# A change to a kernel

A Trainium2 kernel in raw Bass. Each change is traced through the code before it is run; then its result is given, and at the end why.

## The inputs

From the reference program:

~~~python
D_MODEL = 1024
BATCH = 1
SEQ = 512
DEPTH = 2
F_WIDTH = D_MODEL
F_GROUP_DIM = 128
F_GROUPS = F_WIDTH // F_GROUP_DIM
RET_HEADS = 4
RET_DK = D_MODEL // RET_HEADS
RET_DV = D_MODEL // RET_HEADS
RET_QK = RET_HEADS * RET_DK
RET_V = RET_HEADS * RET_DV
CHUNK = 128
ROPE_BASE = 10000.0
DECAY_OFFSET_FWD = 0.0
DECAY_OFFSET_BWD = 0.5
D_FF = 2816
CONV_WIDTH = 3
N_MOD = 6
EPS = 1e-6
IN_SIZES = (F_WIDTH, RET_QK, RET_QK, RET_V, RET_V, D_MODEL, D_MODEL)
D_IN = F_WIDTH + 2 * RET_QK + 2 * RET_V + 2 * D_MODEL
DEPTH_2 = 1
CTX_LEN = 256
GRID_W = 64
N_MOD_2 = 9
M_HEADS = 4
M_HD = 128
M_W = M_HEADS * M_HD
CONV_W = 3
POOL_WINDOWS = (2, 4, 8, 16)
POOL_GROUPS = len(POOL_WINDOWS)
POOL_W = 512
POOL_GW = POOL_W // POOL_GROUPS
MIX_W = M_W + POOL_W
M_COLS = 3 * M_W + 4 * M_HEADS
IN_COLS = M_COLS + POOL_W
_drawn_inputs = setup_inputs
def setup_inputs(seed=0):
    out = dict(first_inputs(seed))
    for name, value in second_inputs(seed + 1).items():
        if name != "x":
            out[name + "_2"] = value
    return out
def setup_inputs(seed=0):
    import zlib
    import numpy as np
    out = dict(_drawn_inputs(seed))
    spreads = {}
    factors = {'norm1_g': 6.387,
     'norm2_g': 5.009,
     'conv_b': 5.343,
     'conv_b_2': 3.691,
     'i_bias_2': 8.0,
     'head_norm_2': 4.978}
    for name, (base, spread) in spreads.items():
        noise = np.random.default_rng([zlib.crc32(name.encode()), seed]).standard_normal(out[name].shape)
        drawn = base * np.exp(spread * noise) if base else spread * noise
        out[name] = __import__('jax').numpy.asarray(drawn.astype(out[name].dtype))
    for name, factor in factors.items():
        out[name] = (out[name] * factor).astype(out[name].dtype)
    return out
~~~

## The kernel

This version passes the check below. Parts that the changes do not touch are left out, as marked.

~~~python
from contextlib import ExitStack
import numpy as np
import concourse.bass as bass
from concourse import mybir
F32 = mybir.dt.float32
F32R = mybir.dt.float32r
ALU = mybir.AluOpType
ACT = mybir.ActivationFunctionType
S = 512
C = 256
D = 1024
DT = 8
FF = 2816
NH = 4
EPS = 1e-6
GATE_ROWS = 36
NS = 4
NW = 3
AHEAD = 2
NSLOT = 18
# ... lines 21 to 28 left out
MODS = [("ada", 0, v, t) for t in range(8) for v in (1, 0)] + \
# ... lines 30 to 37 left out
        self.upto = {}
class Signal:
    def __init__(self, name, sem, plan, step=1):
        self.name, self.sem, self.step, self.n = name, sem, step, 0
# ... lines 42 to 44 left out
    def up(self, *names):
        self.n += self.step
        for name in names:
            self.value[name] = self.n
        return self.step
    def at(self, name):
        return 1 if self.dry else self.value[name]
class Lane:
# ... lines 53 to 55 left out
    def wait_ge(self, signal, *name):
        value = signal.at(name)
        if self.passed.get(signal.name, 0) < value:
            self.passed[signal.name] = value
            self.e.wait_ge(signal.sem, value)
class Ring:
    def __init__(self, name, size, plan):
        self.size, self.n = size, 0
        self.freed = [None] * size
        self.place = {} if plan.dry else plan.places[name]
        plan.places[name] = self.place
    def wait(self, lane, i):
        if self.freed[i] is not None:
            signal, was = self.freed[i]
            lane.wait_ge(signal, *was)
    def hand(self, i, signal, *freed):
        self.freed[i] = (signal, freed)
    def take(self, lane, name, signal, *freed):
        i = self.n % self.size
        self.n += 1
        self.wait(lane, i)
# ... lines 77 to 82 stand in the diff
    def before(self, *name):
        return self.place[name][1] if name in self.place else None
class Walk:
    def __init__(self, load=None, work=None):
        self.load, self.work = load, work
        self.n, self.d, self.done = 16, 0, {("ada", 0, 0), ("ada", 0, 1)}
        self.whole = True
        self.behind = []
        self.pace, self.ticks = (1, 1), 0
    @staticmethod
    def vectors(m):
        which, l, v, t = MODS[m]
        return 2 if which == "mod" and v < 6 else 1
    def half_step(self):
# ... lines 97 to 104 left out
        if d == 1:
            self.n += 1
            which, l, v, t = MODS[m]
            if t == 7:
                self.done.add((which, l, v))
    def step(self):
        for _ in range(2 if self.d == 0 else 1):
            self.half_step()
# ... lines 113 to 115 left out
    def tick(self):
        if self.whole and self.n < len(MODS) and self.vectors(self.n) == 1:
            self.step()
        else:
            self.half_step()
        self.ticks += 1
        some, of = self.pace
        if self.ticks * some // of > (self.ticks - 1) * some // of:
            self.advance()
    def advance(self):
        if self.behind and next(self.behind[0], "over") == "over":
            self.behind.pop(0)
    def drain(self):
        while self.behind:
            self.advance()
def program(nc, ws, wm, xT, cT, params, cond, consts, sel_d, out, plan):
    dry, chunks, upto = plan.dry, plan.chunks, plan.upto
    signals = {}
    ctx = ExitStack()
    with ctx:
        def signal(name, step=1):
# ... lines 137 to 140 left out
        mm = signal("mm")
        whi, hi, ev, sq = (signal(n) for n in ("whi", "hi", "ev", "sq"))
        wlo, lo, dv, ssq, modv = (signal(n) for n in ("wlo", "lo", "dv", "ssq", "modv"))
# ... lines 144 to 147 left out
        par_in, cond_in, idn_in, dft_in, c_in, rope_in, sel_in, mask_in, stored = (
# ... lines 149 to 152 left out
        HH = sb("HH", [128, DT, S], F32R)
        HL = sb("HL", [128, DT, S], F32R)
        GH = sb("GH", [128, NSLOT, S], F32R)
        GL = sb("GL", [128, NSLOT, S], F32R)
# ... lines 157 to 163 left out
        MOD = sb("MOD", [128, 2, 48])
# ... lines 165 to 169 left out
        IDN = sb("IDN", [128, 128])
# ... lines 171 to 174 left out
        TAB = sb("TAB", [128, 2048])
        MASK = TAB[:, 0:896]
        ROPE = [TAB[:, 896:1408], TAB[:, 1408:1920]]
        SEL = TAB[0:GATE_ROWS, 0:1024]
# ... lines 179 to 186 left out
        GC = sb("GC", [128, 10, GATE_ROWS])
# ... lines 188 to 191 left out
        GT = sb("GT", [GATE_ROWS, 4, 768])
        T0, T1, T2, T3 = (GT[:, i, :] for i in range(4))
        DR = GT[0:2, 2, 0:S]
        UH, UL = GHf[:, 0:3072], GLf[:, 0:3072]
        PS = [ctx.enter_context(nc.psum_tensor(f"ps{i}", [128, S], F32)) for i in range(8)]
        STAT, DEN = PS[6], PS[7]
        banks = Ring("banks", 6, plan)
        sa = Ring("sa", 4, plan)
        sd = Ring("sd", 3, plan)
        sw = Ring("sw", 5, plan)
        sn = Ring("sn", 2, plan)
        def SA(*name):
            return SCR[:, sa.of(*name), :]
# ... lines 205 to 210 left out
        def bank(*name):
            return PS[banks.of(*name)]
        def par(name, i, n=1):
            return PAR[:, PCOLS[name] + i:PCOLS[name] + i + n]
        def slot(i, n=S):
            return GH[:, i, 0:n], GL[:, i, 0:n]
        def hx(k, n=S):
            return HH[:, k, 0:n], HL[:, k, 0:n]
        def hc(k):
            a = (k % 2) * 256
            return GH[:, 14 + k // 2, a:a + 256], GL[:, 14 + k // 2, a:a + 256]
# ... lines 222 to 277 left out
        def tensor(e):
            pe = Lane(e)
            cur = {"n": -1, "used": 8}
            def block(*specs):
                if cur["used"] + len(specs) > 8:
                    cur["n"] += 1
                    cur["used"] = 0
                    if dry:
                        chunks.append([])
                    pe.wait_ge(wlo, "w", cur["n"])
                if dry:
                    chunks[cur["n"]].extend(specs)
                a = cur["used"] * 128
                cur["used"] += len(specs)
                b = cur["used"] * 128
                return WH[:, cur["n"] % NW, a:b], WL[:, cur["n"] % NW, a:b]
            def close():
                cur["used"] = 8
            def mm3(o, wh, wl, mh, ml, start, stop):
                e.matmul(o, wh, mh, start=start, stop=False)
                e.matmul(o, wh, ml, start=False, stop=False)
                return e.matmul(o, wl, mh, start=False, stop=stop)
            def ended(inst, *names):
                inst.then_inc(mm.sem, mm.up(*names, ("w", cur["n"])))
                for name in names:
                    upto[name] = cur["n"]
            def done(inst, *names):
                inst.then_inc(mm.sem, mm.up(*names))
                for name in names:
                    upto[name] = cur["n"]
            def take_bank(name, freed_by, *freed):
                return PS[banks.take(pe, name, freed_by, *freed)]
            def lin(name, nk, spec, mov, o, ready=None, bg=True):
                for k in range(nk):
                    if ready:
                        pe.wait_ge(lo, *ready(k))
                    wh, wl = block(spec(k))
                    inst = mm3(o, wh, wl, *mov(k), k == 0, k == nk - 1)
                    if k == nk - 1:
                        ended(inst, name)
                    elif cur["used"] == 8:
                        ended(inst)
                if bg:
                    walk.tick()
# ... lines 322 to 364 left out
            def stat_free():
                if stat["free"]:
                    s, name = stat["free"]
                    pe.wait_ge(s, *name)
# ... lines 369 to 536 left out
                def up(c):
                    p = take_bank(("up", l, c), dv, "up", l, c)
                    lin(("up", l, c), 8, lambda k: ("ffn_up", l, k * 128, c * 128), hx, p[:, :])
# ... lines 540 to 597 left out
            def swiglu(who, f, half, n, mov, ready):
                for jj in range(11):
# ... lines 600 to 605 left out
                             [p0[:, 0:n], p1[:, 0:n]], ready)
                    else:
# ... lines 608 to 615 stand in the diff
                        lambda k: slot(k, n), p[:, 0:n], lambda k: ("shid", who, half, k))
            token_mix(0)
# ... lines 618 to 624 left out
            walk.drain()
# ... lines 626 to 630 left out
            walk.behind.append(x_norms())
            swiglu("c", 0, 1, C, hc, None)
# ... lines 633 to 648 stand in the diff
                for k in range(8):
                    wh, wl = block(("w_in2", 0, k * 128, h * 128))
                    mm3(px[:, :], wh, wl, *hx(k), k == 0, k == 7)
                    inst = mm3(pc[:, 0:C], wh, wl, *hc(k), k == 0, k == 7)
                    if k == 7:
                        ended(inst, ("ux", h), ("uc", h))
# ... lines 655 to 682 stand in the diff
                for c in range(4):
                    inst = mm3(pu[c][:, :], HH[:, k, c * 128:c * 128 + 128], HL[:, k, c * 128:c * 128 + 128], wh, wl, k == 0, k == 7)
                if k == 7:
# ... lines 686 to 729 stand in the diff
                if n < 2:
                    banks.wait(pe, 4 + n % 2)
                elif SCORE_OF[n - 2][0] == "qk":
                    pe.wait_ge(lo, *SCORE_OF[n - 2])
                else:
                    pe.wait_ge(dv, *SCORE_OF[n - 2], 1)
                return PS[4 + n % 2]
            def q_and_k(h, which, P):
                a0 = h * 768
                if which < 2:
                    qk_w["wk"] = block(("w_q" if which == 0 else "w_k", h, 0, 0))
                n, cols = (S, slice(a0 + 256, a0 + 768)) if which < 2 else (C, slice(a0, a0 + 256))
                ended(mm3(P[:, 0:n], *qk_w["wk"], UH[:, cols], UL[:, cols], True, True), ("qk", h, which))
            def scores(h, c):
                P = score_bank("sc", h, c)
                if c == 0:
                    pe.wait_ge(lo, "qk", h, 2)
                done(mm3(P[:, :], *keys(h, c), *slot(12), True, True), ("sc", h, c))
            def sums(h, c):
                if c == 0:
                    if h < 2:
                        for d in range(2):
                            banks.wait(pe, 2 * h + d)
# ... lines 753 to 783 left out
            def normalize(h, d):
                pe.wait_ge(dv, "dinv", h)
                stat_free()
                for t in range(4):
# ... lines 788 to 798 stand in the diff
                    scores(h, c + 1)
                    if c < 2 and h:
                        normalize(h - 1, c)
                    elif 2 <= c < 4 and more:
# ... lines 803 to 821 left out
            def early_tile(nn):
# ... lines 823 to 827 left out
                for k in (0, 1, 2, 4, 5, 6, 7):
                    pe.wait_ge(lo, *(("po", k - 4) if k > 3 else ("mix", k)))
                    wh, wl = block(("w_out2", 0, k * 128, nn * 128))
# ... lines 831 to 841 left out
            for nn in range(4):
                pe.wait_ge(lo, "mix", 3)
                wh, wl = block(("w_out2", 0, 3 * 128, nn * 128))
# ... lines 845 to 862 left out
        def scalar(e):
            act = Lane(e)
            at = {"w": 0}
            def weights(name=None, ahead=AHEAD):
                want = -1 if name is None else upto.get(name, -1)
                while at["w"] <= min(want + ahead, len(chunks) - 1):
                    i = at["w"]
                    src, wh, _ = low_stage(i)
                    act.wait_ge(landed[i % NS], "w", i)
                    if i >= NW:
                        act.wait_ge(mm, "w", i - NW)
                    e.activation(wh, src, ACT.Copy).then_inc(whi.sem, whi.up(("w", i)))
                    at["w"] += 1
# ... lines 876 to 887 left out
            def high(dst, src, *name, **more):
                e.activation(dst, src, ACT.Identity if "bias" in more else ACT.Copy, **more).then_inc(hi.sem, hi.up(name))
# ... lines 890 to 1055 left out
            def conv_ffn(l):
# ... lines 1057 to 1064 left out
                for half in range(2):
                    for jj in range(11):
# ... lines 1067 to 1070 left out
                        for c in (j0, 22 + j0):
# ... lines 1072 to 1076 left out
                            e.activation(T, bank("up", l, c)[:, :], ACT.Identity, scale=par("cw", (l * 3 + 1) * 44 + c),
                                         bias=par("cb", l * 44 + c)).then_inc(ev.sem, ev.up(("up", l, c)))
# ... lines 1079 to 1133 left out
            def swiglu(who, f, half, n, zt):
                for jj in range(11):
# ... lines 1136 to 1140 left out
                    e.activation(T, bank("sa", who, half, jj)[:, 0:n], ACT.Silu).then_inc(ev.sem, ev.up(("sa", who, half, jj)))
                    if not pair:
                        weights(("sb", who, half, jj))
                        walk.tick()
# ... lines 1145 to 1152 stand in the diff
                    act.wait_ge(mm, "sd", who, half, nn)
                    if half == 0:
                        if who == "c" and nn == 0:
                            act.wait_ge(modv, "m", len(MODS) - 1)
                        e.activation(zt(nn), bank("sd", who, 0, nn)[:, 0:n], ACT.Copy).then_inc(ev.sem, ev.up(("sd", who, 0, nn)))
                    else:
                        act.wait_ge(dv, "sd", who, 1, nn)
# ... lines 1160 to 1176 left out
            walk.drain()
            swiglu("x", 0, 0, S, zx)
            swiglu("x", 0, 1, S, zx)
            def x_norms():
                yield from ada_out(0, 0, S, xx, (1, 0))
                act.wait_ge(mm, "sb", "x", 1, 10)
                yield from ada_norm(1, 0, S, hx)
            walk.behind.append(x_norms())
            swiglu("c", 0, 1, C, zc)
            def context_norms():
# ... lines 1187 to 1202 stand in the diff
                    T = take((name, h), lo, "u", h, part)[:, 0:n]
                    act.wait_ge(mm, "uc", h)
                    e.activation(T, bank(name, h)[:, 0:n], ACT.Identity, scale=par("cw2", 4 + h),
# ... lines 1206 to 1249 stand in the diff
                e.activation(maximum(h, d), STAT[:, :], ACT.Copy).then_inc(ev.sem, ev.up(("mx", h, d)))
            def q_and_k(h, which, P):
                weights(("qk", h, which))
                act.wait_ge(mm, "qk", h, which)
# ... lines 1254 to 1263 left out
            def score_bank(*name):
                return PS[4 + SCORES[name] % 2]
            def exponents(h, c):
                for d in range(2):
# ... lines 1268 to 1270 left out
                    src = maximum(h, d)[:, a:b]
# ... lines 1272 to 1294 left out
            def denominators(h):
# ... lines 1296 to 1298 left out
                e.activation(DR, DEN[0:2, :], ACT.Abs).then_inc(ev.sem, ev.up(("den", h)))
            for i in range(2):
                sn.hand(i, lo, "u", NH - 1, 1)
            def normalize(h, d):
                act.wait_ge(mm, "nb", h, d)
                T = SCR[:, 5 + sn.take(act, ("dn", h, d), *((lo, "mix", h) if d == 0 else (dv, "hh", h))), :]
                e.activation(T, STAT[:, :], ACT.Copy).then_inc(ev.sem, ev.up(("nb", h, d)))
                if d:
                    act.wait_ge(dv, "hh", h)
                    act.wait_ge(mm, "ss", ("hn", h - 1) if h else ("an", 1, 1))
                    e.activation(SSQ[:, :], SN("dn", h, 0), ACT.Square).then_inc(sq.sem, sq.up(("hn", h)))
# ... lines 1310 to 1320 stand in the diff
                    exponents(h, c + 1)
                    weigh(h, c)
# ... lines 1323 to 1361 left out
        def vector(e):
            dve = Lane(e)
            at = {"w": 0}
            def weights(name=None, ahead=AHEAD):
                want = -1 if name is None else upto.get(name, -1)
                while at["w"] <= min(want + ahead, len(chunks) - 1):
                    i = at["w"]
                    src, wh, wl = low_stage(i)
                    dve.wait_ge(whi, "w", i)
                    e.tensor_tensor(wl, src, wh.bitcast(F32), ALU.subtract).then_inc(wlo.sem, wlo.up(("w", i)))
                    at["w"] += 1
            def mod_work(m, d):
                which, l, v, t = MODS[m]
# ... lines 1375 to 1377 left out
                if which == "ada":
                    dve.wait_ge(ev, "silu")
                    bias, res = par("adab", l * 48 + v * 8 + t), MOD[:, l, v * 8 + t:v * 8 + t + 1]
                else:
                    dve.wait_ge(ev, "cond", d)
                    bias, res = par("bmod", v * 16 + 2 * t + d), MOD2[:, v * 8 + t, d:d + 1]
# ... lines 1384 to 1398 left out
            def made(inst, *name):
                inst.then_inc(dv.sem, dv.up(name))
            def take(name, freed_by, *freed):
                return SCR[:, 4 + sd.take(dve, name, freed_by, *freed), :]
            def low(dst, src, high_part, *name):
                dve.wait_ge(hi, *name)
                e.tensor_tensor(dst, src, high_part.bitcast(F32), ALU.subtract).then_inc(lo.sem, lo.up(name))
            def low_of(dst, src, high_part, scalar, op, *name):
                dve.wait_ge(hi, *name)
                e.scalar_tensor_tensor(out=dst, in0=src, scalar=scalar, in1=high_part.bitcast(F32), op0=op,
                                       op1=ALU.subtract).then_inc(lo.sem, lo.up(name))
# ... lines 1410 to 1443 left out
            def token_mix(l):
# ... lines 1445 to 1539 left out
                def part_a(h):
                    for w in range(2):
# ... lines 1542 to 1546 left out
                        for half in range(2):
                            A = take(("ropeA", l, h, w, half), lo, "qk", l, h, w, half)
# ... lines 1549 to 1630 left out
            def conv_ffn(l):
# ... lines 1632 to 1643 left out
                for half in range(2):
                    for jj in range(11):
# ... lines 1646 to 1660 left out
                        A, B = SA("up", l, j0), SA("up", l, 22 + j0)
# ... lines 1662 to 1734 left out
            def swiglu(who, f, half, n, zt):
                for jj in range(11):
# ... lines 1737 to 1739 left out
                    if not pair:
                        weights(("sb", who, half, jj))
                        walk.tick()
                    T = SA("sa", who, half, jj)[:, 0:n]
                    dve.wait_ge(mm, "sb", who, half, jj)
# ... lines 1745 to 1752 stand in the diff
                    if half:
                        z = zt(nn)
                        dve.wait_ge(mm, "sd", who, 1, nn)
                        dve.wait_ge(ev, "sd", who, 0, nn)
                        made(e.tensor_tensor(z, bank("sd", who, 1, nn)[:, 0:n], z, ALU.add), "sd", who, 1, nn)
# ... lines 1758 to 1767 left out
            dve.wait_ge(par_in, "par")
# ... lines 1769 to 1776 left out
            walk.drain()
            swiglu("x", 0, 0, S, zx)
            swiglu("x", 0, 1, S, zx)
            def x_norms():
                yield from ada_out(0, 0, 0.5, S, zx, xx, (1, 0))
                yield from ada_norm(1, 0, S, xx, hx)
            walk.behind.append(x_norms())
            swiglu("c", 0, 1, C, zc)
# ... lines 1785 to 1813 stand in the diff
            for T, base in ((T0, 0), (T1, 64)):
                for p, c0, n in ((px, 256, S), (pc, 0, C)):
                    e.tensor_copy(T[0:32, c0:c0 + n], p[base:base + 32, 0:n])
                    inst = e.tensor_copy(T[32:36, c0:c0 + n],
                                         p[base + 32:base + 36, n - 1::-1] if n == S else p[base + 32:base + 36, C - 1::-1])
# ... lines 1819 to 1862 stand in the diff
                return SCR[:, sw.take(dve, name, freed_by, *freed), :]
            def q_and_k(h, which, P):
                weights(("qk", h, which))
                if which < 2:
                    n, dst = S, slot(12 + which)
                else:
                    n, dst = C, (UH[:, h * 768:h * 768 + 256], UL[:, h * 768:h * 768 + 256])
                if which:
                    low_of(dst[1], P[:, 0:n], dst[0], 128.0 ** -0.5, ALU.mult, "qk", h, which)
                else:
                    low(dst[1], P[:, 0:n], dst[0], "qk", h, which)
            def score_bank(*name):
                return PS[4 + SCORES[name] % 2]
            def exponents(h, c):
                for d in range(2):
# ... lines 1878 to 1880 left out
                    if c >= 2:
                        dd = slice(0, 128) if d == 0 else slice(n - 128, n)
                        dve.wait_ge(ev, "mx", h, d)
                        dve.wait_ge(dv, "gct")
                        dve.wait_ge(sel_in, "sel")
# ... lines 1886 to 1895 left out
            def denominators(h):
                dve.wait_ge(ev, "fc")
# ... lines 1898 to 1904 left out
            def normalize(h, d):
# ... lines 1906 to 1909 left out
                if d:
                    A = SN("dn", h, 0)
                    dve.wait_ge(dv, "nrm", h, 1)
                    made(e.tensor_tensor(A, A, T, ALU.add), "hh", h)
            def head_norm(h):
                A = SN("dn", h, 0)
                dve.wait_ge(mm, "bc", ("hn", h))
                dve.wait_ge(sq, "hn", h)
                made(e.scalar_tensor_tensor(out=A, in0=A, scalar=par("hn", h), in1=STAT[:, :], op0=ALU.mult, op1=ALU.mult), "hn1", h)
                dve.wait_ge(dv, "hn1", h)
# ... lines 1920 to 1928 stand in the diff
                    exponents(h, c + 1)
# ... lines 1930 to 1966 left out
        def gpsimd(e):
# ... lines 1968 to 1988 left out
            def low(dst, src, high_part, *name):
                pool.wait_ge(hi, *name)
                e.tensor_tensor(dst, src, high_part.bitcast(F32), ALU.subtract).then_inc(plo.sem, plo.up(name))
# ... lines 1992 to 2025 left out
        def sync(e):
# ... lines 2027 to 2033 left out
            def load(i):
                if i >= NS:
                    sp.wait_ge(wlo, "w", i - NS)
                e.dma_start(stage[:, i % NS, :], ws[i]).then_inc(landed[i % NS].sem, landed[i % NS].up(("w", i)))
            e.dma_start(PAR[:, :], params).then_inc(par_in.sem, par_in.up(("par",)))
# ... lines 2039 to 2043 left out
            e.dma_start(IDN[:, :], consts[:, 0:128]).then_inc(idn_in.sem, idn_in.up(("idn",)))
# ... lines 2045 to 2048 left out
                mod_load(2 * i + 5)
            e.dma_start(DFTF, consts[:, 128:384]).then_inc(dft_in.sem, dft_in.up(("dft",)))
# ... lines 2051 to 2057 stand in the diff
                    for t in range(DT):
                        e.dma_start(xc(t), cT[t]).then_inc(c_in.sem, c_in.up(("c",)))
                if i == select_at:
                    sp.wait_ge(lo, "h", ("an", 1, 1), 7)
                    e.dma_start(SEL, sel_d).then_inc(sel_in.sem, sel_in.up(("sel",)))
                    e.dma_start(TAB[:, 1024:1280], consts[:, 4992:5248]).then_inc(sel_in.sem, sel_in.up(("sel",)))
                load(i)
            for t in range(DT):
                s = out_added(("ao", 2, 0), t)
                sp.wait_ge(*s)
# ... lines 2068 to 2073 stand in the diff
                 *[("hn", h) for h in range(NH)], ("ao", 1, 0), ("an", 2, 0), ("ao", 2, 0)]
        FIRST_SQUARE = {k: before for before, k in zip(NORMS, NORMS[1:])}
        SLOTS_FREE = {("c", 0): ("dn", 1, 1, 7), ("x", 0): ("sd", "c", 0, 7), ("x", 1): ("sd", "x", 0, 7),
                      ("c", 1): ("sd", "x", 1, 7), ("y", 0): ("sum", 3, 5, 1), ("y", 1): ("sd", "y", 0, 7)}
# ... lines 2078 to 2084 left out
        block = ctx.enter_context(nc.Block())
# ... lines 2086 to 2090 left out
def constants():
# ... lines 2092 to 2108 left out
    sel = np.zeros((GATE_ROWS, 8, 128), np.float32)
    for d2 in range(2):
# ... lines 2111 to 2113 left out
    ph = 2 * np.pi * ((j[:256, None] * j[None, :]) % 512) / 512
# ... lines 2115 to 2118 left out
    poolm = np.zeros((4, 512, 512))
# ... lines 2120 to 2127 left out
        poolm[g] = (np.kron(mean(8), mean(64)) - np.eye(512)).T
    return c, sel.reshape(GATE_ROWS, 1024), dft.astype(np.float32), poolm.astype(np.float32)
def kernel(x, c, norm1_g, norm2_g, ada_w, ada_b, w_in, w_fourier, w_ret, w_out, ffn_up, conv_w, conv_b,
# ... lines 2131 to 2135 left out
    A = lambda a: np.ascontiguousarray(a)
    consts, sel, dft, poolm = constants()
    gate = np.zeros((1024, 128), np.float32)
# ... lines 2139 to 2141 left out
    P = np.zeros((128, NP), np.float32)
    def put(name, a, at=0):
        a = A(a)
        P[:, PCOLS[name] + at:PCOLS[name] + at + a.shape[1]] = a
# ... lines 2146 to 2162 left out
    src = {"w_in": A(w_in), "w_fourier": A(w_fourier), "w_ret": A(w_ret), "w_out": A(w_out), "ffn_up": A(ffn_up),
           "ffn_down": A(ffn_down), "ada_w": A(ada_w), "w_mod": A(w_mod_2), "ffn_w_in": A(ffn_w_in_2)[0],
           "ffn_w_out": A(ffn_w_out_2)[0], "w_in2": A(w_in_2), "w_out2": A(w_out_2), "w_q": A(w_q_2)[0],
           "w_k": A(w_k_2)[0], "pool_w": A(pool_w_2)[0], "gate": gate[None], "dft": dft[None], "poolm": poolm}
# ... lines 2167 to 2186 left out
    for i, (which, l, v, t) in enumerate(MODS):
# ... lines 2188 to 2197 left out
~~~

## The check

Each version is built for the chip and then run in the instruction-level simulator with its race detector on. The run must end, and the outputs must be finite and agree with the reference within bounds. A version can fail by a data race, a semaphore race, a deadlock, NaN or inf, wrong values, a read of memory that it has not written, or a refusal by the build. The simulator fills memory that was never written with NaN and refuses most reads of bytes that still belong to an earlier tile.

## Change 1, to the kernel above

~~~diff
--- before.py
+++ after.py
@@ -77,6 +77,11 @@
         before = self.freed[i]
         self.freed[i] = (signal, freed)
         self.place[name] = i, before and (before[0].name, before[1])
+        return i
+    def put(self, lane, i, name, signal, *freed):
+        self.wait(lane, i)
+        self.freed[i] = (signal, freed)
+        self.place[name] = i, None
         return i
     def of(self, *name):
         return self.place[name][0] if name in self.place else 0
@@ -608,8 +613,6 @@
                         lin(("sa", who, half, jj), 8, lambda k: ("ffn_w_in", f, k * 128, j0 * 128), mov, p0[:, 0:n])
                         p1 = take_bank(("sb", who, half, jj), dv, "sb", who, half, jj)
                         lin(("sb", who, half, jj), 8, lambda k: ("ffn_w_in", f, k * 128, (22 + j0) * 128), mov, p1[:, 0:n])
-                if half:
-                    walk.drain()
                 for nn in range(8):
                     p = take_bank(("sd", who, half, nn), dv if half else ev, "sd", who, half, nn)
                     lin(("sd", who, half, nn), 11, lambda k: ("ffn_w_out", f, (half * 11 + k) * 128, nn * 128),
@@ -633,16 +636,37 @@
             def context_norms():
                 yield from ada_out(0, 1, C)
                 yield from ada_norm(1, 1, C)
+            walk.drain()
             walk.behind.append(context_norms())
-            walk.pace = (1, 1)
             pe.wait_ge(lo, "h", ("an", 1, 0), 7)
             for h in range(NH):
                 p = take_bank(("og", h), ev, "og", h)
-                lin(("og", h), 8, lambda k: ("w_in2", 0, k * 128, 1024 + h * 128), hx, p[:, :])
-                for _ in range(5):
-                    walk.tick()
+                lin(("og", h), 8, lambda k: ("w_in2", 0, k * 128, 1024 + h * 128), hx, p[:, :], bg=False)
+                for _ in range(BESIDE_OG[h]):
+                    walk.advance()
+            close()
+            v = {c: take_bank(("v2", c), lo, "v2", c) for c in range(2, 6)}
+            for k in range(8):
+                wh, wl = block(*[("w_in2", 0, k * 128, 512 + q * 128) for q in range(4)])
+                upto["v2x", k] = cur["n"]
+                for c in range(2, 6):
+                    at = slice((c - 2) * 128, (c - 1) * 128)
+                    inst = mm3(v[c][:, :], HH[:, k, at], HL[:, k, at], wh, wl, k == 0, k == 7)
+                if k == 7:
+                    ended(inst, ("v2x",))
+                elif cur["used"] == 8:
+                    ended(inst)
+                for _ in range(BESIDE_V2[k]):
+                    walk.advance()
             walk.drain()
             pe.wait_ge(lo, "h", ("an", 1, 1), 7)
+            px = take_bank(("gx",), dv, "gc")
+            pc = take_bank(("gc",), dv, "gc")
+            for k in range(8):
+                wh, wl = block(("gate", 0, k * 128, 0))
+                mm3(px[:, :], wh, wl, *hx(k), k == 0, k == 7)
+                inst = mm3(pc[:, 0:C], wh, wl, *hc(k), k == 0, k == 7)
+            ended(inst, ("gates",))
             for h in range(NH):
                 px = take_bank(("ux", h), dv, "ux", h)
                 pc = take_bank(("uc", h), dv, "uc", h)
@@ -655,28 +679,30 @@
                     elif cur["used"] == 8:
                         ended(inst)
             close()
-            v = [take_bank(("v2", c), lo, "v2", c) for c in range(6)]
+            v = [take_bank(("v2", c), lo, "v2", c) for c in range(2)]
             for k in range(8):
                 wh, wl = block(*[("w_in2", 0, k * 128, 512 + q * 128) for q in range(4)])
-                for c in range(6):
-                    if c < 2:
-                        a, b = (t[:, c * 128:c * 128 + 128] for t in hc(k))
-                    else:
-                        a, b = HH[:, k, (c - 2) * 128:(c - 1) * 128], HL[:, k, (c - 2) * 128:(c - 1) * 128]
-                    inst = mm3(v[c][:, :], a, b, wh, wl, k == 0, k == 7)
+                for c in range(2):
+                    inst = mm3(v[c][:, :], *(t[:, c * 128:c * 128 + 128] for t in hc(k)), wh, wl, k == 0, k == 7)
                 if k == 7:
-                    ended(inst, ("v2",))
+                    ended(inst, ("v2c",))
                 elif cur["used"] == 8:
                     ended(inst)
-            walk.step()
-            px = take_bank(("gx",), dv, "gc")
-            pc = take_bank(("gc",), dv, "gc")
-            for k in range(8):
-                wh, wl = block(("gate", 0, k * 128, 0))
-                mm3(px[:, :], wh, wl, *hx(k), k == 0, k == 7)
-                inst = mm3(pc[:, 0:C], wh, wl, *hc(k), k == 0, k == 7)
-            ended(inst, ("gates",))
             close()
+            def columns_of_gates():
+                stat_free()
+                pe.wait_ge(dv, "scans")
+                pe.wait_ge(idn_in, "idn")
+                for c in range(10):
+                    src = T3[:, c * 128:c * 128 + 128] if c < 6 else T1[:, (c - 4) * 128:(c - 3) * 128]
+                    inst = e.transpose(STAT[:, c * 36:c * 36 + 36], src, IDN[0:36, 0:36])
+                done(inst, ("tr",))
+                stat["free"] = (ev, ("fc",))
+            def running_max(h, d):
+                stat_free()
+                a = (d * 4 + h) * 128
+                done(e.matmul(STAT[:, :], SEL[:, a:a + 128], T0[:, 256:768], start=True, stop=True), ("mx", h, d))
+                stat["free"] = (ev, ("mx", h, d))
             pu = [take_bank(("pu", c), lo, "pu", c) for c in range(4)]
             for k in range(8):
                 wh, wl = block(*[("w_in2", 0, k * 128, 1552 + q * 128) for q in range(4)])
@@ -686,44 +712,12 @@
                     ended(inst, ("pu",))
                 elif cur["used"] == 8:
                     ended(inst)
+                if k == 1:
+                    columns_of_gates()
+                elif k in (4, 6):
+                    pe.wait_ge(sel_in, "sel")
+                    running_max(0, k // 2 - 2)
             close()
-            stat_free()
-            pe.wait_ge(dv, "scans")
-            pe.wait_ge(idn_in, "idn")
-            for c in range(10):
-                src = T3[:, c * 128:c * 128 + 128] if c < 6 else T1[:, (c - 4) * 128:(c - 3) * 128]
-                inst = e.transpose(STAT[:, c * 36:c * 36 + 36], src, IDN[0:36, 0:36])
-            done(inst, ("tr",))
-            stat["free"] = (ev, ("fc",))
-            def pool_out(g):
-                p = take_bank(("po", g), lo, "po", g)
-                pe.wait_ge(lo, "pm", g)
-                wh, wl = block(("pool_w", g, 0, 0))
-                ended(mm3(p[:, :], wh, wl, *slot(12 + g % 2), True, True), ("po", g))
-            pe.wait_ge(lo, "pu", 3)
-            for g in range(4):
-                p = take_bank(("pm", g), lo, "pm", g)
-                for t in range(4):
-                    ph, pl = block(*[("poolm", g, t * 128, q * 128) for q in range(4)])
-                    inst = mm3(p[:, :], GH[:, 14 + t, g * 128:g * 128 + 128], GL[:, 14 + t, g * 128:g * 128 + 128], ph, pl,
-                               t == 0, t == 3)
-                    if t == 3:
-                        ended(inst, ("pm", g))
-                    else:
-                        ended(inst)
-                if g:
-                    pool_out(g - 1)
-                walk.step()
-            pool_out(3)
-            close()
-            pe.wait_ge(lo, "u", 3, 1)
-            pe.wait_ge(lo, "v2", 5)
-            pe.wait_ge(sel_in, "sel")
-            def running_max(h, d):
-                stat_free()
-                a = (d * 4 + h) * 128
-                done(e.matmul(STAT[:, :], SEL[:, a:a + 128], T0[:, 256:768], start=True, stop=True), ("mx", h, d))
-                stat["free"] = (ev, ("mx", h, d))
             qk_w = {}
             def score_bank(*name):
                 n = SCORES[name]
@@ -788,11 +782,37 @@
                     inst = spread(DV[:, 4 * d + t:4 * d + t + 1], t)
                 done(inst, ("nb", h, d))
                 stat["free"] = (ev, ("nb", h, d))
-            for d in range(2):
-                running_max(0, d)
-            for which in range(3):
-                q_and_k(0, which, score_bank("qk", 0, which))
+            def pool_mean(g):
+                if g == 0:
+                    pe.wait_ge(lo, "pu", 3)
+                p = PS[banks.put(pe, g % 2, ("pm", g), lo, "pm", g)]
+                for t in range(4):
+                    ph, pl = block(*[("poolm", g, t * 128, q * 128) for q in range(4)])
+                    inst = mm3(p[:, :], GH[:, 14 + t, g * 128:g * 128 + 128], GL[:, 14 + t, g * 128:g * 128 + 128], ph, pl,
+                               t == 0, t == 3)
+                    if t == 3:
+                        ended(inst, ("pm", g))
+                    else:
+                        ended(inst)
+            def pool_out(g):
+                p = PS[banks.put(pe, 2 + g % 2, ("po", g), lo, "po", g)]
+                pe.wait_ge(lo, "pm", g)
+                wh, wl = block(("pool_w", g, 0, 0))
+                ended(mm3(p[:, :], wh, wl, *hx(g % 2), True, True), ("po", g))
+            pe.wait_ge(lo, "u", 3, 1)
+            pe.wait_ge(lo, "v2", 1)
+            pool_mean(0)
+            q_and_k(0, 0, score_bank("qk", 0, 0))
+            pool_out(0)
+            q_and_k(0, 1, score_bank("qk", 0, 1))
+            q_and_k(0, 2, score_bank("qk", 0, 2))
+            pool_mean(1)
+            pool_out(1)
+            pool_mean(2)
+            pool_mean(3)
+            pool_out(2)
             scores(0, 0)
+            pool_out(3)
             for h in range(NH):
                 more = h + 1 < NH
                 for c in range(5):
@@ -1145,8 +1165,6 @@
                     act.wait_ge(dv, "sb", who, half, jj)
                     act.wait_ge(mm, *SLOTS_FREE[who, half])
                     high(GH[:, jj, 0:n], T, "shid", who, half, jj)
-                if half:
-                    walk.drain()
                 for nn in range(8):
                     weights(("sd", who, half, nn))
                     walk.tick()
@@ -1187,16 +1205,29 @@
                 yield from ada_out(0, 1, C, xc, (1, 1))
                 act.wait_ge(mm, "sb", "c", 1, 10)
                 yield from ada_norm(1, 1, C, hc)
+            walk.drain()
             walk.behind.append(context_norms())
-            walk.pace = (1, 1)
             for h in range(NH):
                 weights(("og", h))
-                walk.tick()
-                for _ in range(5):
-                    walk.tick()
+                for _ in range(BESIDE_OG[h]):
+                    walk.advance()
                 act.wait_ge(mm, "og", h)
                 e.activation(Z[:, h, :], bank("og", h)[:, :], ACT.Sigmoid).then_inc(ev.sem, ev.up(("og", h)))
+            for k in range(8):
+                weights(("v2x", k))
+                for _ in range(BESIDE_V2[k]):
+                    walk.advance()
             walk.drain()
+            act.wait_ge(mm, "v2x")
+            for c in range(2, 6):
+                high(GH[:, 6 + c, :], bank("v2", c)[:, :], "v2", c)
+            weights(("gates",))
+            act.wait_ge(dv, "d1")
+            e.activation(T2, T1, ACT.Abs).then_inc(ev.sem, ev.up(("a1",)))
+            act.wait_ge(ev, "a1")
+            e.activation(T2, T2, ACT.Exp, scale=-1.0).then_inc(ev.sem, ev.up(("a2",)))
+            act.wait_ge(ev, "a2")
+            e.activation(T2, T2, ACT.Ln, bias=1.0).then_inc(ev.sem, ev.up(("a3",)))
             for h in range(NH):
                 weights(("uc", h))
                 for part, (name, n, a) in enumerate((("ux", S, h * 768 + 256), ("uc", C, h * 768))):
@@ -1206,44 +1237,17 @@
                                  bias=par("cb2", h)).then_inc(ev.sem, ev.up((name, h)))
                     act.wait_ge(dv, name, h)
                     e.activation(T, T, ACT.Silu).then_inc(ev.sem, ev.up(("silu", h, part)))
-                    act.wait_ge(mm, "sd", "c", 1, 7)
                     act.wait_ge(ev, "silu", h, part)
                     high(UH[:, a:a + n], T, "u", h, part)
-            weights(("v2",))
-            act.wait_ge(mm, "v2")
-            for c in range(6):
+            weights(("v2c",))
+            act.wait_ge(mm, "v2c")
+            for c in range(2):
                 high(GH[:, 6 + c, :], bank("v2", c)[:, :], "v2", c)
-            walk.step()
-            weights(("gates",))
-            act.wait_ge(dv, "d1")
-            e.activation(T2, T1, ACT.Abs).then_inc(ev.sem, ev.up(("a1",)))
-            act.wait_ge(ev, "a1")
-            e.activation(T2, T2, ACT.Exp, scale=-1.0).then_inc(ev.sem, ev.up(("a2",)))
-            act.wait_ge(ev, "a2")
-            e.activation(T2, T2, ACT.Ln, bias=1.0).then_inc(ev.sem, ev.up(("a3",)))
-            weights(("pu",))
-            act.wait_ge(mm, "pu")
-            act.wait_ge(mm, "gates")
-            for c in range(4):
-                high(GH[:, 14 + c, :], bank("pu", c)[:, :], "pu", c)
+            weights(("tr",))
             act.wait_ge(dv, "gct")
             act.wait_ge(mm, "tr")
             e.activation(GC[:, 6:10, :].rearrange("p a b -> p (a b)"), STAT[:, 216:360], ACT.Exp,
                          scale=-1.0).then_inc(ev.sem, ev.up(("fc",)))
-            def pool_high(g):
-                weights(("po", g))
-                act.wait_ge(mm, "po", g)
-                high(HH[:, 4 + g, :], bank("po", g)[:, :], "po", g, scale=par("ps", g))
-            for g in range(4):
-                weights(("pm", g))
-                act.wait_ge(mm, "pm", g)
-                if g >= 2:
-                    act.wait_ge(mm, "po", g - 2)
-                high(GH[:, 12 + g % 2, :], bank("pm", g)[:, :], "pm", g)
-                if g:
-                    pool_high(g - 1)
-                walk.step()
-            pool_high(3)
             def running_max(h, d):
                 act.wait_ge(mm, "mx", h, d)
                 act.wait_ge(padd, "out+", ("ao", 0, 0), 6)
@@ -1310,11 +1314,35 @@
             def head_norm(h):
                 act.wait_ge(dv, "hn2", h)
                 high(HH[:, h, :], SN("dn", h, 0), "mix", h)
+            def pool_mean(g):
+                weights(("pm", g))
+                act.wait_ge(mm, "pm", g)
+                if g >= 2:
+                    act.wait_ge(mm, "po", g - 2)
+                high(HH[:, g % 2, :], bank("pm", g)[:, :], "pm", g)
+            def pool_out(g):
+                weights(("po", g))
+                act.wait_ge(mm, "po", g)
+                high(HH[:, 4 + g, :], bank("po", g)[:, :], "po", g, scale=par("ps", g))
             for d in range(2):
+                weights(("mx", 0, d))
                 running_max(0, d)
-            for which in range(3):
-                q_and_k(0, which, score_bank("qk", 0, which))
+            weights(("pu",))
+            act.wait_ge(mm, "pu")
+            for c in range(4):
+                high(GH[:, 14 + c, :], bank("pu", c)[:, :], "pu", c)
+            pool_mean(0)
+            q_and_k(0, 0, score_bank("qk", 0, 0))
+            pool_out(0)
+            q_and_k(0, 1, score_bank("qk", 0, 1))
+            q_and_k(0, 2, score_bank("qk", 0, 2))
+            pool_mean(1)
+            pool_out(1)
+            pool_mean(2)
+            pool_mean(3)
+            pool_out(2)
             exponents(0, 0)
+            pool_out(3)
             for h in range(NH):
                 more = h + 1 < NH
                 for c in range(5):
@@ -1745,8 +1773,6 @@
                     dve.wait_ge(ev, "sa", who, half, jj)
                     made(e.tensor_tensor(T, bank("sb", who, half, jj)[:, 0:n], T, ALU.mult), "sb", who, half, jj)
                     low(GL[:, jj, 0:n], T, GH[:, jj, 0:n], "shid", who, half, jj)
-                if half:
-                    walk.drain()
                 for nn in range(8):
                     weights(("sd", who, half, nn))
                     walk.tick()
@@ -1785,29 +1811,19 @@
             def context_norms():
                 yield from ada_out(0, 1, 0.5, C, zc, xc, (1, 1))
                 yield from ada_norm(1, 1, C, xc, hc)
+            walk.drain()
             walk.behind.append(context_norms())
-            walk.pace = (1, 1)
             for h in range(NH):
                 weights(("og", h))
-                walk.tick()
-                for _ in range(5):
-                    walk.tick()
+                for _ in range(BESIDE_OG[h]):
+                    walk.advance()
+            for k in range(8):
+                weights(("v2x", k))
+                for _ in range(BESIDE_V2[k]):
+                    walk.advance()
             walk.drain()
-            for h in range(NH):
-                weights(("uc", h))
-                for part, (name, n, a) in enumerate((("ux", S, h * 768 + 256), ("uc", C, h * 768))):
-                    T, p = SA(name, h), bank(name, h)
-                    dve.wait_ge(ev, name, h)
-                    made(e.scalar_tensor_tensor(out=T[:, 1:n], in0=p[:, 0:n - 1], scalar=par("cw2", h), in1=T[:, 1:n],
-                                                op0=ALU.mult, op1=ALU.add), "tap", name, h)
-                    dve.wait_ge(dv, "tap", name, h)
-                    made(e.scalar_tensor_tensor(out=T[:, 0:n - 1], in0=p[:, 1:n], scalar=par("cw2", 8 + h), in1=T[:, 0:n - 1],
-                                                op0=ALU.mult, op1=ALU.add), name, h)
-                    low(UL[:, a:a + n], T[:, 0:n], UH[:, a:a + n], "u", h, part)
-            weights(("v2",))
-            for c in range(6):
+            for c in range(2, 6):
                 low(GL[:, 6 + c, :], bank("v2", c)[:, :], GH[:, 6 + c, :], "v2", c)
-            walk.step()
             weights(("gates",))
             dve.wait_ge(mm, "gates")
             px, pc = bank("gx"), bank("gc")
@@ -1819,44 +1835,60 @@
                     made(inst, "gc")
             ib, fb = par("ib", 0)[0:36, :], par("fb", 0)[0:36, :]
             dve.wait_ge(dv, "gc")
+            made(e.tensor_scalar(T1, T1, fb, None, ALU.add), "d1")
             made(e.tensor_scalar(T0, T0, ib, None, ALU.add), "d0")
-            made(e.tensor_scalar(T1, T1, fb, None, ALU.add), "d1")
             made(e.memset(T3, 1.0), "d01")
+            def gates_sum():
+                dve.wait_ge(ev, "a3")
+                made(e.scalar_tensor_tensor(out=T1, in0=T1, scalar=0.0, in1=T2, op0=ALU.min, op1=ALU.subtract), "d2")
+                dve.wait_ge(dv, "d2")
+                made(e.tensor_tensor_scan(T2, T3, T1, 0.0, ALU.mult, ALU.add), "d3")
+            def gates_maximum():
+                dve.wait_ge(dv, "d3")
+                made(e.tensor_tensor(T0, T0, T2, ALU.subtract), "d4")
+                dve.wait_ge(dv, "d4")
+                made(e.tensor_tensor_scan(T1, T3, T0, 0.0, ALU.mult, ALU.max), "d5")
+            def gates_order():
+                dve.wait_ge(dv, "d5")
+                made(e.tensor_tensor(T2, T2, T1, ALU.add), "d6")
+                dve.wait_ge(dv, "d6")
+                e.tensor_copy(T3[0:32, :], T0[0:32, :])
+                e.tensor_copy(T3[32:36, 0:256], T0[32:36, 255::-1])
+                made(e.tensor_copy(T3[32:36, 256:768], T0[32:36, 767:255:-1]), "d7")
+            def gates_last():
+                dve.wait_ge(dv, "d7")
+                e.tensor_copy(T0[0:32, 256:768], T1[0:32, 256:768])
+                made(e.tensor_copy(T0[32:36, 256:768], T1[32:36, 767:255:-1]), "d8")
+                dve.wait_ge(dv, "d8")
+                e.tensor_copy(T1[0:32, 256:768], T2[0:32, 256:768])
+                made(e.tensor_copy(T1[32:36, 256:768], T2[32:36, 767:255:-1]), "scans")
+            for h in range(NH):
+                weights(("uc", h))
+                if h == 1:
+                    gates_sum()
+                elif h == 2:
+                    gates_maximum()
+                elif h == 3:
+                    gates_order()
+                for part, (name, n, a) in enumerate((("ux", S, h * 768 + 256), ("uc", C, h * 768))):
+                    T, p = SA(name, h), bank(name, h)
+                    dve.wait_ge(ev, name, h)
+                    made(e.scalar_tensor_tensor(out=T[:, 1:n], in0=p[:, 0:n - 1], scalar=par("cw2", h), in1=T[:, 1:n],
+                                                op0=ALU.mult, op1=ALU.add), "tap", name, h)
+                    dve.wait_ge(dv, "tap", name, h)
+                    made(e.scalar_tensor_tensor(out=T[:, 0:n - 1], in0=p[:, 1:n], scalar=par("cw2", 8 + h), in1=T[:, 0:n - 1],
+                                                op0=ALU.mult, op1=ALU.add), name, h)
+                    low(UL[:, a:a + n], T[:, 0:n], UH[:, a:a + n], "u", h, part)
+            gates_last()
+            weights(("v2c",))
+            for c in range(2):
+                low(GL[:, 6 + c, :], bank("v2", c)[:, :], GH[:, 6 + c, :], "v2", c)
+            weights(("tr",))
+            dve.wait_ge(mm, "tr")
+            made(e.tensor_copy(GC[:, 0:6, :].rearrange("p a b -> p (a b)"), STAT[:, 0:216]), "gct")
             weights(("pu",))
-            dve.wait_ge(ev, "a3")
-            made(e.scalar_tensor_tensor(out=T1, in0=T1, scalar=0.0, in1=T2, op0=ALU.min, op1=ALU.subtract), "d2")
-            dve.wait_ge(dv, "d2")
-            made(e.tensor_tensor_scan(T2, T3, T1, 0.0, ALU.mult, ALU.add), "d3")
-            dve.wait_ge(dv, "d3")
-            made(e.tensor_tensor(T0, T0, T2, ALU.subtract), "d4")
-            dve.wait_ge(dv, "d4")
-            made(e.tensor_tensor_scan(T1, T3, T0, 0.0, ALU.mult, ALU.max), "d5")
-            dve.wait_ge(dv, "d5")
-            made(e.tensor_tensor(T2, T2, T1, ALU.add), "d6")
-            dve.wait_ge(dv, "d6")
-            e.tensor_copy(T3[0:32, :], T0[0:32, :])
-            e.tensor_copy(T3[32:36, 0:256], T0[32:36, 255::-1])
-            made(e.tensor_copy(T3[32:36, 256:768], T0[32:36, 767:255:-1]), "d7")
-            dve.wait_ge(dv, "d7")
-            e.tensor_copy(T0[0:32, 256:768], T1[0:32, 256:768])
-            made(e.tensor_copy(T0[32:36, 256:768], T1[32:36, 767:255:-1]), "d8")
-            dve.wait_ge(dv, "d8")
-            e.tensor_copy(T1[0:32, 256:768], T2[0:32, 256:768])
-            made(e.tensor_copy(T1[32:36, 256:768], T2[32:36, 767:255:-1]), "scans")
             for c in range(4):
                 low(GL[:, 14 + c, :], bank("pu", c)[:, :], GH[:, 14 + c, :], "pu", c)
-            dve.wait_ge(mm, "tr")
-            made(e.tensor_copy(GC[:, 0:6, :].rearrange("p a b -> p (a b)"), STAT[:, 0:216]), "gct")
-            def pool_low(g):
-                weights(("po", g))
-                low_of(HL[:, 4 + g, :], bank("po", g)[:, :], HH[:, 4 + g, :], par("ps", g), ALU.mult, "po", g)
-            for g in range(4):
-                weights(("pm", g))
-                low(GL[:, 12 + g % 2, :], bank("pm", g)[:, :], GH[:, 12 + g % 2, :], "pm", g)
-                if g:
-                    pool_low(g - 1)
-                walk.step()
-            pool_low(3)
             for i in range(5):
                 sw.hand(i, lo, "u", NH - 1, 1)
             def take_wide(name, freed_by, *freed):
@@ -1920,9 +1952,24 @@
                 dve.wait_ge(ev, "og", h)
                 made(e.tensor_tensor(A, A, Z[:, h, :], ALU.mult), "hn2", h)
                 low(HL[:, h, :], A, HH[:, h, :], "mix", h)
-            for which in range(3):
-                q_and_k(0, which, score_bank("qk", 0, which))
+            def pool_mean(g):
+                weights(("pm", g))
+                low(HL[:, g % 2, :], bank("pm", g)[:, :], HH[:, g % 2, :], "pm", g)
+            def pool_out(g):
+                weights(("po", g))
+                low_of(HL[:, 4 + g, :], bank("po", g)[:, :], HH[:, 4 + g, :], par("ps", g), ALU.mult, "po", g)
+            pool_mean(0)
+            q_and_k(0, 0, score_bank("qk", 0, 0))
+            pool_out(0)
+            q_and_k(0, 1, score_bank("qk", 0, 1))
+            q_and_k(0, 2, score_bank("qk", 0, 2))
+            pool_mean(1)
+            pool_out(1)
+            pool_mean(2)
+            pool_mean(3)
+            pool_out(2)
             exponents(0, 0)
+            pool_out(3)
             for h in range(NH):
                 more = h + 1 < NH
                 for c in range(5):
@@ -2051,7 +2098,7 @@
             e.dma_start(TAB[:, 896:1920], consts[:, 384:1408]).then_inc(rope_in.sem, rope_in.up(("rope",)))
             e.dma_start(MASK, consts[:, 1408:2304]).then_inc(mask_in.sem, mask_in.up(("mask", 0, 0)))
             context_at = upto.get(("o", 1, 7), 0) + NS + 1
-            select_at = upto.get(("og", 3), 0) + NS + 1
+            select_at = upto.get(("gates",), 0) + NS + 1
             for i in range(6, nch):
                 if i == context_at:
                     sp.wait_ge(mm, "o", 1, 7)
@@ -2068,6 +2115,8 @@
                 e.dma_start(out[t], X[:, t, :]).then_inc(stored.sem, stored.up(("out",)))
             sp.wait_ge(stored, "out")
         EARLY = [6, 2]
+        BESIDE_OG = [1, 1, 4, 4]
+        BESIDE_V2 = [1, 0, 1, 2, 2, 2, 1, 1]
         NORMS = [("n1", 0), *[("r", 0, h) for h in range(NH)], ("n2", 0),
                  ("n1", 1), *[("r", 1, h) for h in range(NH)], ("n2", 1),
                  ("an", 0, 1), ("fin",), ("an", 0, 0), ("ao", 0, 0), ("an", 1, 0), ("ao", 0, 1), ("an", 1, 1),
~~~

### Trace

1. The diff in order.
 - `Ring.put` waits on a chosen bank and records a new owner with `None` as its predecessor.
 - `if half: walk.drain()` leaves `swiglu` on PE, ACT and DVE. One `walk.drain()` now stands before `behind.append(context_norms())` on each.
 - The `og` ticks become `BESIDE_OG` advances.
 - `v2` is split: c=2..5 ("v2x") before the context norms end, c=0,1 ("v2c") after `ux/uc`.
 - `gates` moves before `ux/uc`. The scan chain is cut into functions run inside the DVE `u` loop, and `gates_last` right after it.
 - The gate transposes and `running_max(0, d)` go inside the `pu` loop.
 - Pool means use banks 0/1 and HH/HL 0/1 instead of slots 12/13. Pool outputs use banks 2/3, mixed with `q_and_k(0, ..)`.
 - `select_at` follows `("gates",)`. Two lists are added.

2. Do the engines advance the generators alike? PE advances after each `og`; ACT and DVE advance after `weights(("og", h))`. Counts are 1,1,4,4, then 1,0,1,2,2,2,1,1, then a drain on each. ACT reads bank `og` h only after its advances, and PE runs those same advances by program order before it takes the bank that this read frees. PE takes the four `v2` banks after all the `og` advances; two are freed by `ev og 0` and `og 1`, whose advances PE has already run. No cycle.

3. Moved drain: `x_norms` may now reach into the c-half `sd` loop. It is appended before `swiglu("c", 0, 1, ..)` and drained before `og`, so `Z[:, h, :]` is still written after it. Its hx output keeps `act.wait_ge(mm, "sb", "x", 1, 10)`. The definitions of zx and zc are left out and cannot be settled from print. `MODS` is finished earlier, as `modv "m" len(MODS)-1` is waited at c/0/0, so the dropped `walk.step()` calls seem to carry no vector work.

4. Banks, six in the ring, `og` starting at b: `og` b..b+3; v2 2..5 on b+4, b+5, b, b+1; gx b+2, gc b+3; ux/uc 0 on b+4, b+5; 1 on b, b+1; 2 on b+2, b+3; 3 on b+4, b+5; v2 0,1 on b, b+1; pu b+2..b+5. Each take waits for the last owner's `lo`, `dv` or `ev`, and DVE or ACT raises each without needing the take that waits on it. gx and gc both wait for the single "gc", the last copy in that block.

5. Weight chunks. `close()` precedes v2x: V..V+3 for eight blocks of four. Gates fill G=V+4 exactly, so the one `ended` at the end frees it. At k=7 ACT may ask for V+5, which needs `mm w V+2`, raised at k=5. `weights(("gates",))` asks for G+2 and needs `w G-1`, raised at v2x k=7. No cycle.

6. Does a v2 write hit live shid data? `GH[:, 8..11]` is written after `act.wait_ge(mm, "v2x")`, later in PE order than `sd c 1 7`. The removed `act.wait_ge(mm, "sd", "c", 1, 7)` is covered the same way by `mm "uc"`, and the Trainium skill says matmuls complete in program order. The DVE halves follow `hi`.

7. Gate scans. The DVE order is now d1, d0, d01. ACT needs only d1 for `T2 = Abs(T1)`. `gates_sum` waits a3 and then writes T1, which the Abs has finished reading. d3 follows the wait on d2, a later `dv` count than d01, so T3 is set. d4 follows d3 and so d0, and T0 is set. Waits d5, d6, d7 and d8 each stand before their readers. No same-engine dependency lost its wait; the skill's warning about unsynchronised DVE read-after-write does not bite. ACT raises a3 before the `u` loop, so DVE at h=1 is not held by its own work.

8. Transposes inside `pu`. Chunks are M..M+3. After k=1 PE waits for `scans`, raised before DVE's v2c work. `tr` has upto M. DVE does `weights(("tr",))` to M+2, then copies STAT to `gct`; ACT reads STAT only after `gct` and raises `fc`; PE writes STAT again only after `stat_free` sees `fc`. STAT is never touched by two engines at once.
 PE k=4 needs wlo M+2: done. k=6 needs M+3: DVE `weights(("pu",))` needs whi M+3, which ACT gives in `weights(("mx", 0, 0))` (to M+4) before it waits for the matmul. M+5 is asked at `mx 0 1`, needs `w M+2` from k=5, and PE raises that before the k=6 maximum. DVE gets whi M+5, then runs on. No deadlock.

9. SEL arrives at load G+5, after `lo h an 1 1 7`. The context norms need chunks no later than about G+1, already loaded. PE waits `sel_in` with both DMAs counted.

10. Is the earlier maximum copy safe? ACT writes `maximum(0, d)` now before the `pu` high parts. Its location is left out; it keeps the wait on `padd "out+" ("ao", 0, 0), 6`, which points to an old output tile rather than slots 14..17.
 `pu` high parts into GH 14..17 follow `mm "pu"`, later than gates, uc and v2c, the last readers of hc.

11. Pool tiles. ACT writes `HH[:, g % 2, :]` after `mm pm g`, so after `pu`, the last reader of hx 0,1. For g=2,3 it waits `mm po g-2`; DVE's HL write follows that `hi`. PE `pool_out` waits `lo pm g`. `mix 0` later overwrites HH 0, but `bc hn 0` is behind `po 3` in PE order. Slots 12/13 now belong to q and k alone.
 Banks: pm2 waits `lo pm 0`, pm3 `lo pm 1`, po2 `lo po 0`, po3 `lo po 1`; `sums` uses `banks.wait(2h+d)` and sees those `put` owners. `banks.wait(pe, 4 + n % 2)` covers the first two uses of `score_bank`, qk 0 0 and qk 0 1.

12. Chunks of that stretch, from P: pm0 P,P+1; qk0, po0, qk1 in P+2; pm1 t0 in P+2, t1,t2 in P+3, t3 and po1 in P+4; pm2 P+5,P+6; pm3 P+7,P+8; po2, po3 P+9. qk2 reuses qk1's weights in P+2 before pm1 ends that chunk. ACT's `weights(("pm", 2))` asks for P+8 and needs `w P+5`, raised at pm2 t1; pm3 asks for P+10 and needs `w P+7`, raised at its t1. PE needs P+7 only after DVE's pm2 weights. `po 3` follows `scores(0, 0)` on PE, and follows `exponents(0, 0)` on ACT and DVE: same order.

13. New operands are HH/HL float32r matmul inputs and VectorE or ScalarE writes to SBUF with at most one PSUM input, all legal. `BESIDE_*` are defined before the `Block`, beside `EARLY`.

14. Nothing printed breaks. The riskiest new access is the reuse of HH/HL 0,1 for pool means, closed by `act.wait_ge(mm, "po", g - 2)` and by `mm pm g` lying behind `pu`. What remains open is the left-out home of `maximum`, zx and zc. The version is expected to pass.

Verdict before the run: it passes the check (chance of passing: 80 in 100).

### Result

The version passed the check. It also gave the right result on a Trainium2 chip.

## Why change 1 passed

A near version deadlocked:

~~~text
DeadlockException: Deadlock detected!
simulate(): machine quiescent with 74 timeline(s) still parked — deadlock:
  core 0 I-13485: parked on SemWait { wait: SyncWait { sync_type: semaphore, id: 103, ant_name: Some("s_ev"), wait_mode: sem_ge_imm, wait_value: Some(315), wait_reg: None }, receive_overhead_ns: 29 }
  core 0 I-13502:
~~~

From that version to this one:

~~~diff
--- before.py
+++ after.py
@@ -1244,5 +1244,5 @@
             for c in range(2):
                 high(GH[:, 6 + c, :], bank("v2", c)[:, :], "v2", c)
-            weights(("pu",))
+            weights(("tr",))
             act.wait_ge(dv, "gct")
             act.wait_ge(mm, "tr")
@@ -1326,5 +1326,7 @@
                 high(HH[:, 4 + g, :], bank("po", g)[:, :], "po", g, scale=par("ps", g))
             for d in range(2):
+                weights(("mx", 0, d))
                 running_max(0, d)
+            weights(("pu",))
             act.wait_ge(mm, "pu")
             for c in range(4):
@@ -1882,7 +1884,8 @@
             for c in range(2):
                 low(GL[:, 6 + c, :], bank("v2", c)[:, :], GH[:, 6 + c, :], "v2", c)
-            weights(("pu",))
+            weights(("tr",))
             dve.wait_ge(mm, "tr")
             made(e.tensor_copy(GC[:, 0:6, :].rearrange("p a b -> p (a b)"), STAT[:, 0:216]), "gct")
+            weights(("pu",))
             for c in range(4):
                 low(GL[:, 14 + c, :], bank("pu", c)[:, :], GH[:, 14 + c, :], "pu", c)
~~~

The tightest place is the STAT work moved inside the `pu` loop. Blocks of four specs give chunks M..M+3. At k=4 PE runs `running_max(0, 0)`, whose `stat_free()` waits for `fc`; the wait for `("w", M+2)` can pass only after k=5.

ACT converts up to the named chunk plus `AHEAD` = 2, and chunk i needs `act.wait_ge(mm, "w", i - NW)`. `weights(("tr",))` reaches M+2 and needs only w M-1, so ACT goes on to raise `fc`. `weights(("mx", 0, 0))` reaches M+4 and needs w M+1, raised at k=3. `weights(("mx", 0, 1))` reaches M+5 and needs w M+2, raised at k=5, before that maximum.

In the near version ACT called `weights(("pu",))` first. That reaches M+5 and needs w M+2, while PE stands at k=4 waiting for ACT's `fc`. DVE's own early `weights(("pu",))` waits for `whi` M+5 and so holds back `gct`, which `fc` also needs. The message shows I-13485 parked on `s_ev` at 315; this is likely PE's wait for `fc`, since the message names neither engine nor name. The deciding rule, staging depth against a wait inside the loop, comes from the code.

The trace in hindsight. The forecast was right. Step 8 decided it: it places `tr` at M, the lookahead at M+2, M+4 and M+5, and the matmul that frees the buffer for M+5 at k=5, and it orders `tr`, `gct` and `fc` before PE writes STAT again. It does not name the matmul at k=3 that M+4 needs. The recounts of steps 4, 5 and 12 agree with the code: banks in a ring of six, gates in V+4, pool chunks P to P+9. The pass settles, for the simulator's check, the doubts about `maximum`, zx and zc in steps 3 and 10, which rested on left-out lines; step 10's "old output tile" and step 3's remark on `MODS` were partly guesses. Step 14 named the HH/HL reuse as riskiest, while the near run shows the chunk lookahead was the tighter place.

To carry over. When a wait on another engine moves inside a loop that consumes staged weights, compute for each `weights(...)` call the furthest chunk it converts and the matmul that frees its buffer, and check that PE reaches that matmul without needing anything the caller raises later.
